# Block with gated convolution, differential attention and a fast-multiplied gated feed-forward

A Trainium2 kernel in Tile, and a series of changes to it. Each change is traced through the code, then its result is given.

The kernel streams weight chunks from HBM on the sync queue. It rounds each on ScalarE to a high part, takes the remainder as a low part on VectorE or by an accumulating DMA, and multiplies both on TensorE. Attention and the epilogues, the convolution's included, are Python generators that `resume()` advances one yield at a time, and the convolution's taps wait in `side`, so their instructions fall between the chunks. The feed-forward runs in three groups of 4, 4 and 3 column blocks; each `fast_block` mixes s units, which are seven-product fast multiplications, with plain g and u units. The products use eight PSUM banks, four from `acc` and four from `aux`. Tile orders everything through slots and semaphores, with `wh` and `wb` holding two tiles each and `lhi` and `llo` eight.

## The inputs

The reference program's inputs, by name, type and shape:

~~~text
x: float32 [1, 256, 2048]
norm1_g: float32 [1, 2048]
w_in: float32 [1, 2048, 5120]
q_norm_g: float32 [1, 128]
k_norm_g: float32 [1, 128]
lambda_q1: float32 [1, 128]
lambda_k1: float32 [1, 128]
lambda_q2: float32 [1, 128]
lambda_k2: float32 [1, 128]
subln_g: float32 [1, 256]
conv_w: float32 [1, 31, 1, 1024]
conv_b: float32 [1, 1024]
conv_ln_g: float32 [1, 1024]
conv_ln_b: float32 [1, 1024]
w_out: float32 [1, 2048, 2048]
norm2_g: float32 [1, 2048]
w_gate: float32 [1, 2048, 5632]
w_up: float32 [1, 2048, 5632]
w_down: float32 [1, 5632, 2048]
~~~

## The kernel

This version passes the check below. Parts that the changes do not touch are left out, as marked.

~~~python
import math
from collections import deque
from contextlib import ExitStack
import numpy as np
import concourse.bass as bass
import concourse.tile as tile
from concourse import mybir
from concourse.masks import make_identity
from concourse._compat import with_exitstack
F32 = mybir.dt.float32
F32R = mybir.dt.float32r
AF = mybir.ActivationFunctionType
ALU = mybir.AluOpType
AX = mybir.AxisListType
P = 128
D = 2048
S = 256
NM = S // P
CHUNK = 64
H = 4
DH = 128
E = 2 * DH
CC = 1024
NCT = CC // P
W = 31
FF = 5632
KD = D // P
N = 512
LINE = 128
EPS = 1e-6
LN_EPS = 1e-5
LAMBDA_INIT = 0.8 - 0.6 * math.exp(0.0)
THETA = 10000.0
MASKED = -1.0e30
ROWS = (("norm1_g", "g1", KD), ("norm2_g", "g2", KD), ("subln_g", "sg", 2),
        ("conv_b", "cb", NCT), ("conv_ln_g", "lg", NCT), ("conv_ln_b", "lb", NCT))
VECS = ("q_norm_g", "k_norm_g", "lambda_q1", "lambda_k1", "lambda_q2", "lambda_k2")
NR = sum(n for _, _, n in ROWS)
AT = {key: sum(n for _, _, n in ROWS[:i]) for i, (_, key, _) in enumerate(ROWS)}
NK = 2
WARM = 17
XLOADS = {0: range(0, 1), 1: range(1, 4), 3: range(4, 8), 5: range(8, 12), 7: range(12, 16)}
XSQUARES = 4
XWHOLE = 40
FIRST_CUTS = (1, 1)
OPENING = KD // NK + 1
CONV_TILES = 2
AHEAD = 2
RAW_BUFS = 5
AUX = 4
LAG = (1, 3, 3)
COPY_LAG = 2
HL_BUFS = 3
KTILE_US = 1.30
TAP_US = 0.396
CHAIN_US = 0.127
LO_US = 0.568
FGROUPS = (4, 4, 3)
HK = KD // 2
NS = 4
REST = [k for k in range(KD) if k % HK >= NS]
TWOS = [tuple(REST[i : i + 2]) for i in range(0, len(REST), 2)]
BY_DMA = dict(g=TWOS[:2], u=TWOS[1::2])
ORDER = "sggsggsuusuu"
FIRST_ORDER = "gsggsgsuusuu"
HD = N // P
NDS = (4, 4, 2)
DORDERS = {4: (ORDER, ORDER), 3: ("gguusggsuu", "gggsgsuuuu")}
HD_LAG = 3
DOWN_BY_DMA = {4: (dict(g=(0, 1), u=(1,)),) * 2, 3: (dict(g=(), u=()),) * 2}
Q1, Q6, Q7, Q5, Q2, Q4, Q3, QX = range(8)
PRODUCTS = ((Q6, 5, 1), (Q7, 6, 2), (Q5, 4, 3), (Q4, 3, 0), (Q1, 0, 5), (Q2, 1, 6), (Q3, 2, 4))
SUMMED = 4
HI_AHEAD, LO_AHEAD = 3, 2
PAIR_BUFS = 2
SILU_LAG = 1
FIRSTS = [sum(FGROUPS[: g + 1]) for g in range(len(FGROUPS))]
def rope_constants():
    inv = np.float32(THETA) ** (-np.arange(0, DH, 2, dtype=np.float32) / np.float32(DH))
    ang = np.arange(S, dtype=np.float32)[:, None] * inv[None, :].astype(np.float32)
    c, s = np.cos(ang), np.sin(ang)
    return np.ascontiguousarray(
        np.stack([np.concatenate([c, c], -1), np.concatenate([-s, s], -1)], 1).astype(np.float32)
    )
def w_in_columns():
    q, k, v, a, g = (np.arange(1024) + 1024 * i for i in range(5))
    c = CONV_TILES * P
    conv = [part[i : i + c] for i in range(0, CC, c) for part in (g, a)]
    return np.concatenate([*conv, k[:N], q[:N], k[N:], q[N:], v])
# ... lines 90 to 94 left out
):
    nc = tc.nc
    PSUM = bass.MemoryType.PSUM
    act, dve, pool, pe, sp = nc.scalar, nc.vector, nc.gpsimd, nc.tensor, nc.sync
    const = ctx.enter_context(tc.tile_pool(name="const", bufs=1))
    lhs = ctx.enter_context(tc.tile_pool(name="lhs", bufs=KD // 2))
    wp = ctx.enter_context(tc.tile_pool(name="wp", bufs=4))
    early = ctx.enter_context(tc.tile_pool(name="early", bufs=2))
    prestack = ExitStack()
    pre = prestack.enter_context(tc.tile_pool(name="pre", bufs=2))
    small = prestack.enter_context(tc.tile_pool(name="small", bufs=4))
    acc_ps = ctx.enter_context(tc.tile_pool(name="acc", bufs=4, space=PSUM))
    aux_ps = ctx.enter_context(tc.tile_pool(name="aux", bufs=AUX, space=PSUM))
    h = [pre.tile([P, D], F32, tag=f"h{m}", name=f"h{m}", bufs=1) for m in range(NM)]
    away = ctx.enter_context(tc.tile_pool(name="away", bufs=1, space=bass.MemoryType.DRAM))
    hd = [away.tile([P, D], F32, tag=f"hd{m}", name=f"hd{m}") for m in range(NM)]
    ident = const.tile([P, P], F32, tag="ident", name="ident")
    make_identity(nc, ident)
    neghalf = const.tile([P, 8], F32, tag="neghalf", name="neghalf")
    pool.memset(neghalf, -0.5)
    def warm_up(n):
        warm = aux_ps.tile([P, N], F32, tag="aux", name="ps_warm")
        for _ in range(n):
            pe.transpose(warm[:, :P], ident, ident)
    warm_up(WARM)
    cols = const.tile([P, NR], F32, tag="cols", name="cols")
    act.dma_start(out=cols, in_=gains)
    act.copy(small.tile([P, 8], F32, tag="rsq", name="first"), neghalf)
    def col(key, k):
        return cols[:, AT[key] + k : AT[key] + k + 1]
    cw = pre.tile([P, LINE * 2], F32, tag="cw", name="cw", bufs=1)[:, : NCT * W].rearrange("p (c w) -> p c w", c=NCT)
    gcs = {}
    neg_lam = const.tile([P, 1], F32, tag="neg_lam", name="neg_lam")
    rt = pre.tile([P, NM, 2, DH], F32, tag="vb", name="rt")
    gb = pre.tile([P, 2, DH], F32, tag="att", name="gb", bufs=4)
    lamv = pre.tile([P, 4, DH], F32, tag="vc", name="lamv")
    def late_loads():
        sp.dma_start(out=cw.rearrange("p c w -> p (c w)"), in_=conv_w)
        for t, v in ((gb, vecs[:2]), (lamv, vecs[2:])):
            sp.dma_start(out=t, in_=v.rearrange("(o v) d -> o v d", o=1).to_broadcast(list(t.shape)))
        sp.dma_start(out=rt, in_=rope.rearrange("(m p) c d -> p m c d", p=P))
    def late_constants():
# ... lines 137 to 143 left out
        for i, key in enumerate("qk"):
            for m in range(NM):
                t = pre.tile([P, 2, DH], F32, tag=f"gcs{key}{m}", name=f"gcs{key}{m}", bufs=1)
# ... lines 147 to 150 left out
        lp = pre.tile([P, 2, DH], F32, tag="att", name="lp", bufs=4)
# ... lines 152 to 155 left out
    ls = const.tile([P, 2], F32, tag="ls", name="ls")
    def negative_lambda():
        le = const.tile([P, 2], F32, tag="le", name="le")
        act.activation(le, ls, AF.Exp)
        pool.tensor_tensor(neg_lam, le[:, 1:2], le[:, 0:1], ALU.subtract)
        pool.tensor_scalar(neg_lam, neg_lam, 1.0, -LAMBDA_INIT, ALU.mult, ALU.add)
    def rsqrt_mean(dst, ss, n, eps):
        k = dst.shape[-1]
        t = small.tile([P, 8], F32, tag="rsq", name="rsq")
        pool.tensor_scalar(t[:, :k], ss, 1.0 / n, eps, ALU.mult, ALU.add)
        pool.tensor_tensor(dst, t[:, :k], neghalf[:, :k], ALU.pow)
    halves = {}
    def lhs_pair(pfx, k):
        if k % 2 == 0:
            halves[pfx] = lhs_two(pfx, k)
        return tuple(t[:, k % 2, :] for t in halves[pfx])
    def lhs_two(pfx, k):
        return tuple(lhs.tile([P, 2, S], F32R, tag=f"l{x}", name=f"{pfx}{x}{k}") for x in ("hi", "lo"))
    def split_scaled(pair, src, scale):
        hi, lo = pair
        act.activation(hi, src, AF.Copy, scale=scale)
        dve.scalar_tensor_tensor(lo, src, scale, hi.bitcast(F32), ALU.mult, ALU.subtract)
    running = []
    def start(gen):
        running.append(gen)
    def resume():
        chunks_done[0] += 1
        for g in list(running):
            if next(g, StopIteration) is StopIteration:
                running.remove(g)
    def lag(n):
        for _ in range(n):
            yield
    held = [0]
    def room(n, hold=0):
        while held[0] + n > AUX:
            yield
        held[0] += hold
# ... lines 194 to 196 left out
    def spend(us):
        credit[0] -= us
    def run_side():
        credit[0] = min(credit[0] + KTILE_US, KTILE_US)
        while side and credit[0] > 0:
            side_step()
    def side_step():
        two = side[:2]
        turn[0] += 1
        q = two[turn[0] % len(two)]
        spend(TAP_US if len(two) > 1 else TAP_US + CHAIN_US)
        q.popleft()()
        if not q:
            side.remove(q)
    chunks = []
    before = {}
    def block(w, cols, ks, xs, done=None, bkey=None, first=True, last=True, spare=False, cuts=()):
        ks = list(ks)
        cols = [(cols, N)] if isinstance(cols, int) else cols
# ... lines 216 to 227 left out
    def load_chunk(c):
        view = lambda t: t.rearrange("p (k n) -> p k n", n=c["width"])[:, : c["nk"]]
        c["view"] = view
        if c.get("spare_raw"):
            c["raw"] = view(early.tile([P, 4 * N], F32, tag="wb", name="raw")[:, : NK * N])
        else:
            c["raw"] = view(wp.tile([P, NK * N], F32, tag="raw", name="raw", bufs=RAW_BUFS))
        o = 0
        rows = c["w"].rearrange("(k p) n -> p k n", p=P)
        for col, n in c["cols"]:
            sp.dma_start(out=c["raw"][:, :, o : o + n], in_=rows[:, c["rows"], col : col + n])
            o += n
    def round_chunk(c):
        c["hi"] = c["view"](wp.tile([P, NK * N], F32R, tag="whi", name="whi", bufs=HL_BUFS))
        act.copy(c["hi"], c["raw"])
        if c["by_dma"]:
            c["lo"] = c["view"](wp.tile([P, NK * N], F32R, tag="wlo", name="wlo", bufs=HL_BUFS))
            act.activation(c["lo"], c["raw"], AF.Copy, scale=-1.0)
            pool.dma_start(out=c["lo"], in_=c["raw"].bitcast(F32R), accum_op=ALU.add)
    def split_chunk(c):
        if not c["by_dma"]:
            c["lo"] = c["view"](wp.tile([P, NK * N], F32R, tag="wlo", name="wlo", bufs=HL_BUFS))
            dve.tensor_tensor(c["lo"], c["raw"], c["hi"].bitcast(F32), ALU.subtract)
            spend(LO_US * c["nk"] * c["width"] / N)
    def operand(xs, k):
        while (pair := xs(k)) is None:
            while side:
                side_step()
            resume()
        return pair
    accs = {}
    def multiply(c):
        hi, lo = c["hi"], c["lo"]
        key = c["bkey"]
        if c["first"]:
            if c["spare"]:
# ... lines 264 to 266 left out
                accs[key] = [aux_ps.tile([P, N], F32, tag="aux", name="acc") for _ in range(NM)]
            else:
                accs[key] = [acc_ps.tile([P, N], F32, tag="acc", name="acc") for _ in range(NM)]
# ... lines 270 to 272 left out
        def first_half(m, j):
            ms = slice(m * P, (m + 1) * P)
            xhi, xlo = operand(c["xs"], c["k0"] + j)
            pe.matmul(ps[m], xhi[:, ms], hi[:, j, :], start=c["first"] and j == 0, stop=False)
            pe.matmul(ps[m], xlo[:, ms], hi[:, j, :], start=False, stop=False)
        def second_half(m, j):
            ms = slice(m * P, (m + 1) * P)
            xhi, _ = operand(c["xs"], c["k0"] + j)
            pe.matmul(ps[m], xhi[:, ms], lo[:, j, :], start=False, stop=c["last"] and j == nk - 1)
# ... lines 282 to 305 left out
        def load(k):
            if k not in loaded:
                loaded.add(k)
                if k in before:
                    before[k]()
                chunks[k]["load" if chunks[k].get("kind") != "s" else "fetch"](chunks[k])
        def split_next():
            chunks[j]["split"](chunks[j])
            split.add(j)
        ahead = [[k for k in which if k >= pairs[2]] for which in (raws, pairs)]
        place = [{k: a for a, k in enumerate(which)} for which in (raws, pairs)]
        def freed(side, t):
            which, bufs = ((raws, RAW_BUFS), (pairs, PAIR_BUFS))[side]
            if not ahead[side] or pairs[2] - 1 not in loaded:
                return None
            k = which[place[side][ahead[side][0]] - bufs]
            return k if k in split and (t >= k or not chunks[k]["by_dma"]) else None
        def load_freed(t):
            while True:
                ready = [(k, side) for side in range(2) if (k := freed(side, t)) is not None]
                if not ready:
                    return
                load(ahead[min(ready)[1]].pop(0))
# ... lines 329 to 354 left out
    rstd1 = [const.tile([P, 1], F32, tag=f"rstd1_{m}", name=f"rstd1_{m}") for m in range(NM)]
    eps1 = [const.tile([P, 1], F32, tag=f"eps1_{m}", name=f"eps1_{m}") for m in range(NM)]
    def square_sum(src, accum, **kw):
        junk = pre.tile([P, N], F32, tag="junk", name="junk", bufs=1)
        act.activation(junk[:, : src.shape[-1]], src, AF.Square, accum_out=accum, **kw)
    qkT = {key: pre.tile([P, 2 * H, S], F32, tag=f"{key}T", name=f"{key}T", bufs=1) for key in "qk"}
    def x_load(ks):
        half = qkT["qk"[ks[0] // 8]]
        sp.dma_start(out=half[:, ks[0] % 8 : ks[-1] % 8 + 1, :], in_=xt[:, ks[0] : ks[-1] + 1, :])
    def x_split(ks):
        for k in ks:
            xT[k] = lhs_pair("x", k)
            split_scaled(xT[k], qkT["qk"[k // 8]][:, k % 8, :], col("g1", k))
    def x_square(n):
        part = lambda i: qkT["qk"[i // 2]][:, i % 2 * XSQUARES : (i % 2 + 1) * XSQUARES, :]
        act.activation(part(n), part(n), AF.Square)
        if n:
            dve.tensor_tensor(part(0), part(0), part(n), ALU.add)
    def x_norm():
# ... lines 374 to 383 left out
        ps = aux_ps.tile([P, N], F32, tag="aux", name="ps_n")
# ... lines 385 to 387 left out
        ss = small.tile([P, NM], F32, tag="ss1", name="ss1")
# ... lines 389 to 396 left out
    NB = N // P
    HN = N // 2
    UP = NB * (S + W - 1)
    upad = [pre.tile([P, -(-UP // LINE) * LINE], F32, tag=f"upad{b}", name=f"upad{b}", bufs=1)[:, :UP].rearrange(
# ... lines 401 to 403 left out
    y = pre.tile([P, NCT, S], F32, tag="y", name="y", bufs=1)
    def glu_done(c0, nct, ps):
# ... lines 406 to 410 left out
        for m in range(NM):
            sig.append(pre.tile([P, HN], F32, tag="p1", name="sig"))
# ... lines 413 to 415 left out
        for m in range(NM):
            u = pre.tile([P, HN], F32, tag="wt", name="u", bufs=4)
# ... lines 418 to 422 left out
        pt = aux_ps.tile([P, 2, S], F32, tag="aux", name="ps_u")
# ... lines 424 to 433 left out
    def tap(k, ct):
        src = upad[ct // NB][:, ct % NB, k : k + S]
        wk = cw[:, ct, k : k + 1]
        dve.scalar_tensor_tensor(y[:, ct, :], src, wk, y[:, ct, :], ALU.mult, ALU.add)
        if k == W - 1:
            tapped[ct // NB] += 1
            if tapped[ct // NB] == NB:
                start(conv_back(ct // NB))
    tapped = [0, 0]
    ytok = {}
    stats = [small.tile([P, 2, dve.BN_STATS_DIM], F32, tag=f"stats{m}", name=f"stats{m}", bufs=1) for m in range(NM)]
    mixc = {}
    mixa = {}
    def conv_back(b):
# ... lines 448 to 450 left out
        for m in range(NM):
            pt = aux_ps.tile([P, N], F32, tag="aux", name="ps_y")
# ... lines 453 to 468 left out
        act.activation(small.tile([P, 8], F32, tag="rsq", name="first"), neghalf, AF.Silu)
        mv = small.tile([P, NM, 2], F32, tag="mv", name="mv")
        for m in range(NM):
            dve.bn_aggr(mv[:, m, :], stats[m].rearrange("p a b -> p (a b)"))
        lnr = small.tile([P, NM], F32, tag="lnr", name="lnr")
        rsqrt_mean(lnr, mv[:, :, 1], 1.0, LN_EPS)
        lnb = small.tile([P, NM], F32, tag="lnb", name="lnb")
# ... lines 476 to 482 left out
        for b in range(2):
            for t in range(NB // 2):
                yield from room(1)
                pt = aux_ps.tile([P, 2, S], F32, tag="aux", name="ps_ln")
# ... lines 487 to 490 left out
                for j in range(2):
                    ct = b * NB + 2 * t + j
                    z = pre.tile([P, S], F32, tag="p1", name="z")
                    act.activation(z, pt[:, j, :], AF.Silu, bias=col("lb", ct), scale=col("lg", ct))
                    hi = pre.tile([P, S], F32R, tag="mchi", name=f"mchi{ct}", bufs=NCT)
                    lo = pre.tile([P, S], F32R, tag="mclo", name=f"mclo{ct}", bufs=NCT)
# ... lines 497 to 501 left out
    v_sb = [pre.tile([P, H * E], F32, tag=f"v{m}", name=f"v{m}", bufs=1) for m in range(NM)]
    def qk_done(key, b, ps):
# ... lines 504 to 507 left out
        if key == "q":
            while not all((k, b, m) in placed for k in "qk" for m in range(NM)):
                yield
            if b == 0:
                negative_lambda()
            for hd in (2 * b, 2 * b + 1):
                start(attend_scores(hd))
                yield from lag(4)
    placed = set()
    def qk_rows(key, b, m, ps):
        G = N // DH
        spend(1.65)
        ss = small.tile([P, G], F32, tag="ssq", name="ssq")
        for j in range(G):
            square_sum(ps[:, j * DH : (j + 1) * DH], ss[:, j : j + 1], scale=DH ** -0.5)
        f = small.tile([P, G], F32, tag="f" + key, name="f" + key, bufs=4)
        pool.tensor_scalar(ss, ss, eps1[m], 1.0, ALU.add, ALU.mult)
        pool.tensor_tensor(f, ss, neghalf[:, :G], ALU.pow)
        if key == "q":
            fqs[b, m] = f
        yield from lag(LAG[0])
        t1 = pre.tile([P, G, DH], F32, tag="vb", name="t1")
        t2 = pre.tile([P, G, DH], F32, tag="vc", name="t2")
        tab = gcs[key, m]
        hd = DH // 2
        raw = ps.rearrange("p (g d) -> p g d", g=G)
        bc = lambda ap, n: ap.unsqueeze(1).to_broadcast([P, G, n])
        dve.tensor_tensor(t1, raw, bc(tab[:, 0, :], DH), ALU.mult)
        dve.tensor_tensor(t2[:, :, :hd], raw[:, :, hd:], bc(tab[:, 1, :hd], hd), ALU.mult)
        dve.tensor_tensor(t2[:, :, hd:], raw[:, :, :hd], bc(tab[:, 1, hd:], hd), ALU.mult)
        dve.tensor_tensor(t1, t1, t2, ALU.add)
        yield from lag(LAG[1])
        if key == "k":
            for j in range(G):
                act.activation(t1[:, j, :], t1[:, j, :], AF.Copy, scale=f[:, j : j + 1])
            yield from lag(LAG[2])
        yield from room(1, 1)
        pt = aux_ps.tile([P, G, P], F32, tag="aux", name="ps_qk")
        for j in range(G):
            pe.transpose(pt[:, j, :], t1[:, j, :], ident)
        yield from lag(COPY_LAG)
        held[0] -= 1
        act.copy(qkT[key][:, b * G : (b + 1) * G, m * P : (m + 1) * P], pt)
        placed.add((key, b, m))
    wTs = {}
    fqs = {}
    eps_s = small.tile([P, H, NM], F32, tag="eps_s", name="eps_s", bufs=1)
    def attend_scores(hd):
# ... lines 556 to 558 left out
        for m in range(NM):
            L = (m + 1) * P
            sc = aux_ps.tile([P, 2, S], F32, tag="aux", name="ps_s")
            for c in range(2):
                g = 2 * hd + c
                pe.matmul(sc[:, c, :L], qkT["q"][:, g, m * P : (m + 1) * P], qkT["k"][:, g, :L],
                          start=True, stop=True)
            scs.append(sc)
        yield from lag(3)
        nmxs, fs, prs, sms = [], [], [], []
        for m in range(NM):
            L = (m + 1) * P
            sc = scs[m]
            dve.memset(sc[:CHUNK, :, L - CHUNK : L], MASKED)
            nmx = small.tile([P, 2], F32, tag="nmx", name="nmx")
            dve.tensor_reduce(nmx, sc[:, :, :L], AX.X, ALU.max, negate=True)
            f = fqs[hd // 2, m][:, hd % 2 * 2 : hd % 2 * 2 + 2]
            dve.tensor_tensor(nmx, nmx, f, ALU.mult)
            nmxs.append(nmx)
            fs.append(f)
        spend(0.1)
        yield from lag(3)
        for m in range(NM):
            L = (m + 1) * P
            pr = pre.tile([P, 2, S], F32, tag="pr", name="pr", bufs=4)
            sm = small.tile([P, 2], F32, tag="sm", name="sm")
            for c in range(2):
                act.activation(pr[:, c, :L], scs[m][:, c, :L], AF.Exp, bias=nmxs[m][:, c : c + 1],
                               scale=fs[m][:, c : c + 1], accum_out=sm[:, c : c + 1])
            prs.append(pr)
            sms.append(sm)
        held[0] -= 2
        yield from lag(2)
        wts = []
        for m in range(NM):
            L = (m + 1) * P
            r = small.tile([P, 1], F32, tag="r", name="r")
            c = small.tile([P, 1], F32, tag="a1", name="c")
            dve.reciprocal(r, sms[m][:, 1:2])
            dve.scalar_tensor_tensor(c, sms[m][:, 0:1], neg_lam, r, ALU.mult, ALU.mult)
            wt = pre.tile([P, S], F32, tag="wt", name="wt", bufs=4)
            dve.scalar_tensor_tensor(wt[:, :L], prs[m][:, 1, :L], c, prs[m][:, 0, :L], ALU.mult, ALU.add)
            pool.tensor_scalar(eps_s[:, hd, m : m + 1], sms[m][:, 0:1], sms[m][:, 0:1], EPS, ALU.mult, ALU.mult)
            wts.append(wt)
        spend(0.3)
        spend(0.4)
        yield from lag(4)
        yield from room(1)
        pt = aux_ps.tile([P, 3, P], F32, tag="aux", name="ps_wt")
        pe.transpose(pt[:, 0, :], wts[0][:, :P], ident)
        pe.transpose(pt[:, 1, :], wts[1][:, :P], ident)
        pe.transpose(pt[:, 2, :], wts[1][:, P:], ident)
        wT = qkT["q"][:, 2 * hd : 2 * hd + 2, :].rearrange("p g s -> p (g s)")[:, : 3 * P].rearrange("p (k s) -> p k s", k=3)
        act.copy(wT, pt)
        wTs[hd] = wT
    def v_done(b, ps):
        yield
        for m in range(NM):
            act.activation(v_sb[m][:, b * N : (b + 1) * N], ps[m], AF.Copy, scale=rstd1[m])
        yield
        for hd in (2 * b, 2 * b + 1):
            start(attend_values(hd))
            yield
    def attend_values(hd):
        while hd not in wTs:
            yield
        wT = wTs.pop(hd)
        atts = []
        yield from room(1, 1)
        o = aux_ps.tile([P, NM, E], F32, tag="aux", name="ps_o")
        for m in range(NM):
            for k in range(m + 1):
                pe.matmul(o[:, m, :], wT[:, (0 if m == 0 else 1 + k), :], v_sb[k][:, hd * E : (hd + 1) * E],
                          start=k == 0, stop=k == m)
        yield
        ss = small.tile([P, NM], F32, tag="sso", name="sso")
        for m in range(NM):
            square_sum(o[:, m, :], ss[:, m : m + 1], scale=E ** -0.5)
        r = small.tile([P, NM], F32, tag="ro", name="ro")
        pool.tensor_tensor(ss, ss, eps_s[:, hd, :], ALU.add)
        pool.tensor_tensor(r, ss, neghalf[:, :NM], ALU.pow)
        yield from lag(2)
        for m in range(NM):
            at_ = pre.tile([P, E], F32, tag="att", name="att", bufs=4)
            act.activation(at_, o[:, m, :], AF.Copy, scale=r[:, m : m + 1])
            atts.append(at_)
        held[0] -= 1
        yield
        yield from room(1)
        pt = aux_ps.tile([P, 2, S], F32, tag="aux", name="ps_at")
# ... lines 649 to 651 left out
        for e in range(2):
            mixa[2 * hd + e] = lhs_pair("a", 2 * hd + e) if hd >= 2 else tuple(
                pre.tile([P, S], F32R, tag=t, name=t, bufs=4) for t in ("mahi", "malo"))
# ... lines 655 to 661 left out
    ss2 = [const.tile([P, 4], F32, tag=f"ss2_{m}", name=f"ss2_{m}") for m in range(NM)]
    rstd2s = const.tile([P, NM], F32, tag="rstd2", name="rstd2")
    rstd2 = [rstd2s[:, m : m + 1] for m in range(NM)]
    def out_done(n, ps):
# ... lines 666 to 671 left out
        for t in range(0, N // P, 2):
            k = n * (N // P) + t
            yield from room(1)
            pt = aux_ps.tile([P, 2, S], F32, tag="aux", name="ps_h")
            for i in range(2):
                for m in range(NM):
                    pe.transpose(pt[:, i, m * P : (m + 1) * P], h[m][:, (k + i) * P : (k + i + 1) * P], ident)
            if k % HK == 0:
                hn.append(early.tile([P, HK, S], F32, tag="wb", name="hn"))
            rows = hn[k // HK][:, k % HK : k % HK + 2, :]
            for i in range(2):
                act.activation(rows[:, i, :], pt[:, i, :], AF.Copy, scale=col("g2", k + i))
            hi, lo = lhs_two("h", k)
            act.copy(hi, rows)
            dve.tensor_tensor(lo, rows, hi.bitcast(F32), ALU.subtract)
            for i in range(2):
                hT[k + i] = (hi[:, i, :], lo[:, i, :])
            yield
        for m in range(NM):
            square_sum(h[m][:, cs], ss2[m][:, n : n + 1])
            pool.dma_start(out=hd[m][:, cs], in_=h[m][:, cs])
        if n == D // N - 1:
            yield
            ss = small.tile([P, NM], F32, tag="ssh", name="ssh")
# ... lines 696 to 701 left out
            ffn["pool"] = ctx.enter_context(tc.tile_pool(name="ffn", bufs=1))
            start(make_forms())
    ffn = {}
    actT = {}
    sil = {}
    def silu_done(ps):
        yield
        for m in range(NM):
            sil[m] = ffn["pool"].tile([P, N], F32, tag=f"sum{m}", name="sil")
            act.activation(sil[m], ps[m], AF.Silu, scale=rstd2[m])
    def up_done(j, ps):
        fp = ffn["pool"]
        aa = []
        for m in range(NM):
            a = fp.tile([P, N], F32, tag=f"sum{2 + m}", name="a")
            dve.scalar_tensor_tensor(a, ps[m], rstd2[m], sil[m], ALU.mult, ALU.mult)
            aa.append(a)
        yield from lag(4)
        yield from transposed(j, aa)
    def transposed(j, aa):
        last = j + 1 in FIRSTS and NDS[group_of(j)[0]] < HD
        b = j - group_of(j)[1]
        for t in range(N // P // 2):
            pool_, tag = (acc_ps, "acc") if last else (aux_ps, "aux")
            pt = pool_.tile([P, 2, S], F32, tag=tag, name="ps_a")
            for i in range(2):
                for m in range(NM):
                    c = (2 * t + i) * P
                    pe.transpose(pt[:, i, m * P : (m + 1) * P], aa[m][:, c : c + P], ident)
            g = group_of(j)[0]
            nd = NDS[g]
            if b < 2 and 2 * t < nd:
                if not b and not t:
                    raw_act[g] = ffn["pool"].tile([P, 2, nd, S], F32, tag="draw", name="raw_act")
                act.copy(raw_act[g][:, b, 2 * t : 2 * t + 2, :], pt)
                yield from lag(3 if last else 6)
                if b and 2 * t + 2 == nd:
                    start(make_down_forms(g))
                continue
            hi, lo = lhs_two("a", j * (N // P) + 2 * t)
            act.copy(hi, pt)
            yield from lag(1 if last else 2)
            dve.tensor_tensor(lo, pt, hi.bitcast(F32), ALU.subtract)
            for i in range(2):
                actT[j * (N // P) + 2 * t + i] = (hi[:, i, :], lo[:, i, :])
            yield from lag(1 if last else 3 if closing(j) else 4)
    def closing(j):
        return j + 1 in FIRSTS and NDS[group_of(j)[0]] == HD
    def group_of(j):
        j0 = 0
        for g, nb in enumerate(FGROUPS):
            if j < j0 + nb:
                return g, j0
            j0 += nb
    raw_act = {}
    down_forms = {}
    def make_down_forms(g):
        nd = NDS[g]
        gap = lambda: lag(5 if FGROUPS[g] == 4 else 2)
        raw = raw_act.pop(g)
        a11, a21 = (raw[:, 0, :, m * P : (m + 1) * P] for m in range(NM))
        a12, a22 = (raw[:, 1, :, m * P : (m + 1) * P] for m in range(NM))
        one = lambda tag, dt, name: lhs.tile([P, 4, P], dt, tag=tag, name=name)[:, :nd]
        hi = [one("lhi", F32R, "dhi") for _ in range(4)]
        lo = [one("llo", F32R, "dlo") for _ in range(4)]
        f4, f5, f6, f2 = (one(t, F32, "dsums") for t in ("lhi", "lhi", "llo", "llo"))
        act.copy(hi[0], a11)
        dve.scalar_tensor_tensor(f4, a21, -1.0, a22, ALU.mult, ALU.subtract)
        yield from gap()
        act.copy(hi[1], a12)
        dve.scalar_tensor_tensor(f5, f4, -1.0, a11, ALU.mult, ALU.subtract)
        yield from gap()
        act.activation(hi[2], a22, AF.Copy, scale=-1.0)
        dve.tensor_tensor(f6, a11, a21, ALU.subtract)
        yield from gap()
        hs = ffn["pool"].tile([P, 2, nd, P], F32R, tag="dhs", name="dhs")
        for i, f in ((0, f4), (1, f5)):
            act.copy(hs[:, i], f)
        dve.tensor_tensor(f2, a12, f5, ALU.subtract)
        yield from gap()
        act.copy(hi[3], f2)
        for i, a in ((0, a11), (1, a12)):
            dve.tensor_tensor(lo[i], a, hi[i].bitcast(F32), ALU.subtract)
            yield from gap()
        dve.scalar_tensor_tensor(lo[2], a22, -1.0, hi[2].bitcast(F32), ALU.mult, ALU.subtract)
        yield from gap()
        dve.tensor_tensor(lo[3], f2, hi[3].bitcast(F32), ALU.subtract)
        yield from gap()
        ls = ffn["pool"].tile([P, 4, nd, P], F32R, tag="draw", name="dls")
        act.copy(ls[:, 3], f6)
        for i, (f, h) in enumerate(((f4, hs[:, 0]), (f5, hs[:, 1]), (f6, ls[:, 3]))):
            dve.tensor_tensor(ls[:, i], f, h.bitcast(F32), ALU.subtract)
            if i:
                yield from gap()
        down_forms[g] = {f: (hi[i], lo[i]) for i, f in enumerate((0, 1, 3, 2))}
        down_forms[g].update({4: (hs[:, 0], ls[:, 0]), 5: (hs[:, 1], ls[:, 1]), 6: (ls[:, 3], ls[:, 2])})
    forms = {}
    def make_forms():
        fp = ffn["pool"]
        rep = fp.tile([P, S], F32, tag="sum1", name="rep")
        for m in range(NM):
            act.activation(rep[:, m * P : (m + 1) * P], ident, AF.Identity, bias=rstd2[m], scale=0.0)
        yield
        ps = aux_ps.tile([P, N], F32, tag="aux", name="ps_r")
# ... lines 806 to 808 left out
        rb = fp.tile([P, S], F32, tag="sum2", name="rb")
        act.copy(rb, ps[:, :S])
        yield
        for i in range(2):
            for k in range(0, HK, 4):
                t = hn[i][:, k : k + 4, :]
                dve.tensor_tensor(t, t, rb.unsqueeze(1).to_broadcast([P, 4, S]), ALU.mult)
                yield
        nr = HK - NS
        chi = fp.tile([P, 2 * nr, S], F32R, tag="chi", name="chi")
        clo = fp.tile([P, 2 * nr, S], F32R, tag="clo", name="clo")
# ... lines 820 to 829 left out
        fhi = fp.tile([P, 7, NS, P], F32R, tag="fhi", name="fhi")
        flo = fp.tile([P, 7, NS, P], F32R, tag="flo", name="flo")
        f = fp.tile([P, 7, NS, P], F32, tag="wh", name="sums", bufs=2)
# ... lines 833 to 851 left out
    def load_pair(c):
        c["b"] = early.tile([P, 4, N], F32, tag="wb", name="wb")
        for i, kind in enumerate("ug"):
            w, col = c["from"][kind]
            sp.dma_start(out=c["b"][:, 2 * i : 2 * i + 2, :],
                         in_=w.rearrange("(k p) n -> p k n", p=P)[:, c["rows"], col : col + N])
    def round_pair(c):
        fp = ffn["pool"]
        assert "pair" in forms
        b = c["b"]
        c["t"] = t = fp.tile([P, 4, N], F32, tag="wt", name="wt")
        c["hi"] = fp.tile([P, 7, N], F32R, tag="wh", name="wh", bufs=2)
        dve.tensor_tensor(t[:, 2:4], b[:, 1:3], b[:, 0:1].to_broadcast([P, 2, N]), ALU.subtract)
        dve.tensor_tensor(t[:, 1], b[:, 1], t[:, 3], ALU.add)
        dve.tensor_tensor(t[:, 0], t[:, 1], b[:, 3], ALU.subtract)
        act.copy(c["hi"][:, SUMMED:], b[:, 1:])
    def split_pair(c):
        act.copy(c["hi"][:, :SUMMED], c["t"])
        lob = ffn["pool"].tile([P, 7 - SUMMED, N], F32R, tag="wlb", name="wlb", bufs=2)
        lot = ffn["pool"].tile([P, SUMMED, N], F32R, tag="wlt", name="wlt", bufs=2)
        dve.tensor_tensor(lob, c["b"][:, 1:], c["hi"][:, SUMMED:].bitcast(F32), ALU.subtract)
        dve.tensor_tensor(lot, c["t"], c["hi"][:, :SUMMED].bitcast(F32), ALU.subtract)
        c["lo"] = [lot[:, i] for i in range(SUMMED)] + [lob[:, i] for i in range(7 - SUMMED)]
    def sum_bank(c, i):
        sums = c["sums"]
        if i not in sums:
            tag, pool_ = ("acc", acc_ps) if i < 4 else ("aux", aux_ps)
            sums[i] = pool_.tile([P, N], F32, tag=tag, name=f"q{i}")
        return sums[i]
# ... lines 881 to 895 left out
    def multiply_two(c):
# ... lines 897 to 903 left out
        def first_half(m):
            ms = slice(m * P, (m + 1) * P)
            ps = sum_bank(c, qs[m])
            pe.matmul(ps, xs[i][0][:, ms], hi[:, i, :], start=i == 0 and bool(c["first"].get(qs[m])), stop=False)
            pe.matmul(ps, xs[i][1][:, ms], hi[:, i, :], start=False, stop=False)
        def second_half(m):
            ms = slice(m * P, (m + 1) * P)
            for i in range(2):
                pe.matmul(sum_bank(c, qs[m]), xs[i][0][:, ms], lo[:, i, :], start=False,
                          stop=i == 1 and bool(c["last"].get(qs[m])))
        if c is chunks[-1]:
            for i in range(2):
# ... lines 916 to 918 left out
            for a in range(0, N, N // 2):
                cs = slice(a, a + N // 2)
                ps = acc_ps.tile([P, N], F32, tag="acc", name=f"qe{a}")[:, : N // 2]
                for i in range(2):
# ... lines 923 to 925 left out
                for i in range(2):
                    pe.matmul(ps, xs[i][0][:, P:], lo[:, i, cs], start=False, stop=i == 1)
                c["sums"]["ends"].append(ps)
        else:
            for i in range(2):
# ... lines 931 to 936 left out
        if c["done"]:
            start(c["done"](c["sums"]))
    def fast_block(order, pairs, twos, sources, operands, half, whole, by_dma=dict(g=(), u=())):
        units, sums = [], {}
        left = dict(s=list(pairs), g=list(twos), u=list(twos))
        for kind in order:
            what = left[kind].pop(0)
            c = dict(kind=kind, sums=sums, done=None, first={}, last={}, rows=what["rows"], **operands)
            if kind == "s":
                c.update(p=what["p"], fetch=load_pair, by_dma=False, round=round_pair, split=split_pair, multiply=multiply_pair,
                         uses=[q for q, _, _ in PRODUCTS])
                c["from"] = sources
            else:
                w, col = sources[kind]
                c.update(ks=what["ks"], w=w, nk=2, width=N, cols=[(col, N)], by_dma=what["k"] in by_dma[kind],
                         load=load_chunk, round=round_chunk, split=split_chunk, multiply=multiply_two,
                         uses=(Q3, QX) if kind == "u" else (Q2, Q4))
            units.append(c)
        assert not any(left.values())
        for q in range(8):
            users = [c for c in units if q in c["uses"]]
            users[0]["first"][q] = users[-1]["last"][q] = True
        [c for c in units if c["kind"] != "u"][-1]["done"] = half
        units[-1].update(done=whole, prompt=True)
        chunks.extend(units)
    def gate_up_block(j):
        fast_block(ORDER if j > 1 else FIRST_ORDER, [dict(p=p, rows=slice(p, p + HK + 1, HK)) for p in range(NS)],
                   [dict(ks=ks, rows=slice(ks[0], ks[1] + 1, ks[1] - ks[0]), k=ks) for ks in TWOS],
                   dict(g=(w_gate, j * N), u=(w_up, j * N)),
                   dict(pairs=lambda: forms.get("pair"), plain=lambda k: forms["plain"][k]),
                   products_done, lambda sums: block_done(j, sums),
                   BY_DMA if j > 1 and j not in FIRSTS else dict(g=(), u=BY_DMA["u"]))
    def down_pass(g, j0, nb):
        k0 = j0 * HD
        nd = NDS[g]
        ks = [k for k in range(nb * HD) if k >= 2 * HD or k % HD >= nd]
        twos = [dict(ks=(k0 + a, k0 + b), rows=slice(k0 + a, k0 + b + 1, b - a), k=i)
                for i, (a, b) in enumerate(zip(ks[::2], ks[1::2]))]
        for i, order in enumerate(DORDERS[nb]):
            n = 2 * i
            end = {}
            fast_block(order, [dict(p=p, rows=slice(k0 + p, k0 + p + HD + 1, HD)) for p in range(nd)], twos,
                       dict(g=(w_down, n * N), u=(w_down, (n + 1) * N)),
                       dict(pairs=lambda: down_forms.get(g), plain=actT.get),
                       lambda sums, n=n, end=end: down_half(g, n, sums, end),
                       lambda sums, n=n, end=end: down_whole(g, n, sums, end), DOWN_BY_DMA[nb][i])
    halfway = {}
    def bank_sums(q):
        w1, u2, u3, w4 = (ffn["pool"].tile([P, N], F32, tag=f"sum{i}", name=f"sum{i}") for i in range(4))
        act.copy(w1, q[Q1])
        yield
        dve.tensor_tensor(u2, q[Q6], w1, ALU.add)
        dve.tensor_tensor(u3, q[Q7], u2, ALU.add)
        dve.tensor_tensor(w4, q[Q5], u3, ALU.add)
        dve.tensor_tensor(u2, q[Q5], u2, ALU.add)
        dve.tensor_tensor(w1, q[Q2], w1, ALU.add)
        dve.tensor_tensor(u3, q[Q4], u3, ALU.add)
        return (w1, u3), (u2, w4)
    def products_done(q):
        g, u = yield from bank_sums(q)
        halfway.update(u=u)
        yield from lag(SILU_LAG)
        for t in g:
            act.activation(t, t, AF.Silu)
        halfway.update(g=g)
    def block_done(j, q):
        while "u" not in halfway:
            yield
        u = halfway.pop("u")
        for m, i in enumerate((Q3, QX)):
            dve.tensor_tensor(u[m], q[i], u[m], ALU.add)
        while "g" not in halfway:
            yield
        g = halfway.pop("g")
        for m in range(NM):
            dve.tensor_tensor(u[m], u[m], g[m], ALU.mult)
        yield from lag(6 if closing(j) else 4)
        yield from transposed(j, u)
    hend = []
    def at_end(g, n):
        return g == len(FGROUPS) - 1 and n + 2 == D // N
    def fetch_end():
        t = ffn["pool"].tile([P, 7, NS, P], F32, tag="fhi", name="hend")
        t = t.rearrange("p a b c -> p (a b c)")
        for m in range(NM):
            hend.append(t[:, m * 2 * N : (m + 1) * 2 * N])
            sp.dma_start(out=hend[m], in_=hd[m][:, D - 2 * N :])
    def down_half(g, n, q, end):
        gs, us = yield from bank_sums(q)
        if not at_end(g, n):
            end.update(us=us)
            yield from lag(HD_LAG)
        for m in range(NM):
            cs = slice(n * N, (n + 1) * N)
            if not at_end(g, n):
                pool.dma_start(out=hd[m][:, cs], in_=gs[m], accum_op=ALU.add)
            else:
                dve.tensor_tensor(hend[m][:, :N], hend[m][:, :N], gs[m], ALU.add)
# ... lines 1035 to 1039 left out
        end.update(us=us)
    def down_whole(g, n, q, end):
        while "us" not in end:
            yield
# ... lines 1044 to 1091 left out
    def last_row_but_one(q):
        yield
        dve.tensor_tensor(hend[1][:, N:], hend[1][:, N:], q[QX], ALU.add)
# ... lines 1095 to 1100 left out
    def opening(i):
        def begin():
            if i in XLOADS:
                x_load(XLOADS[i])
            x_split(chunks[i]["ks"])
            if not i:
                start(x_norm())
        return begin
    def x_whole():
        for m in range(NM):
            sp.dma_start(out=h[m], in_=x[m * P : (m + 1) * P, :])
# ... lines 1112 to 1116 left out
_FLAT = {"x": (S, D), "xt": None, "w_in": (D, 5120), "conv_w": (W, CC), "w_out": (D, D), "w_gate": (D, FF),
         "w_up": (D, FF), "w_down": (FF, D)}
def kernel(**inputs):
# ... lines 1120 to 1130 left out
    for name, a in given.items():
        a = np.ascontiguousarray(a)
        arrays[f"in_{name}_dram"] = a
        args.append(nc.dram_tensor(f"in_{name}_dram", a.shape, mybir.dt.from_np(a.dtype), kind="ExternalInput").ap())
    args.append(nc.dram_tensor("out_0_dram", (S, D), F32, kind="ExternalOutput").ap())
# ... lines 1136 to 1140 left out
~~~

## The check

Each version is built for the chip and then run in the instruction-level simulator with its race detector on. The run must end, and the outputs must be finite and agree with the reference within bounds. A version can fail by a data race (a PSUM bank conflict among them), a semaphore race, a deadlock, NaN or inf, wrong values, a read of memory that it has not written, or a refusal by the build. The simulator fills memory that was never written with NaN and refuses most reads of bytes that still belong to an earlier tile. Tile gives a tile its slot at its first write; tiles of one tag take their slots in the order in which the code first writes them, while other ready work may be reordered; a deadlock over slots is found when the kernel is built.

## Change 1, to the kernel above

~~~diff
--- before.py
+++ after.py
@@ -64,10 +64,10 @@
 ORDER = "sggsggsuusuu"
 FIRST_ORDER = "gsggsgsuusuu"
 HD = N // P
-NDS = (4, 4, 2)
-DORDERS = {4: (ORDER, ORDER), 3: ("gguusggsuu", "gggsgsuuuu")}
+NDS = (4, 4, 3)
+DORDERS = {4: (ORDER, ORDER), 3: ("gsussgguu", "ggsgssuuu")}
 HD_LAG = 3
-DOWN_BY_DMA = {4: (dict(g=(0, 1), u=(1,)),) * 2, 3: (dict(g=(), u=()),) * 2}
+DOWN_BY_DMA = {4: (dict(g=(0, 1), u=(1,)),) * 2, 3: (dict(g=(), u=()), dict(g=(0,1), u=(0,)))}
 Q1, Q6, Q7, Q5, Q2, Q4, Q3, QX = range(8)
 PRODUCTS = ((Q6, 5, 1), (Q7, 6, 2), (Q5, 4, 3), (Q4, 3, 0), (Q1, 0, 5), (Q2, 1, 6), (Q3, 2, 4))
 SUMMED = 4
@@ -733,9 +733,18 @@
             if b < 2 and 2 * t < nd:
                 if not b and not t:
                     raw_act[g] = ffn["pool"].tile([P, 2, nd, S], F32, tag="draw", name="raw_act")
-                act.copy(raw_act[g][:, b, 2 * t : 2 * t + 2, :], pt)
+                end = min(2 * t + 2, nd)
+                act.copy(raw_act[g][:, b, 2 * t : end, :], pt[:, : end - 2 * t])
+                if end < 2 * t + 2:
+                    if not b:
+                        odd[g] = lhs_two("a", j * (N // P) + end)
+                    hi, lo = (x[:, b] for x in odd[g])
+                    act.copy(hi, pt[:, 1])
+                    yield from lag(2)
+                    dve.tensor_tensor(lo, pt[:, 1], hi.bitcast(F32), ALU.subtract)
+                    actT[j * (N // P) + end] = (hi, lo)
                 yield from lag(3 if last else 6)
-                if b and 2 * t + 2 == nd:
+                if b and end == nd:
                     start(make_down_forms(g))
                 continue
             hi, lo = lhs_two("a", j * (N // P) + 2 * t)
@@ -754,6 +763,7 @@
                 return g, j0
             j0 += nb
     raw_act = {}
+    odd = {}
     down_forms = {}
     def make_down_forms(g):
         nd = NDS[g]
~~~

The change raises the last group's `NDS` to three pairs, stores each block's leftover tile in a shared `odd` pair, and gives its down passes the orders "gsussgguu" and "ggsgssuuu" with some low parts by DMA. Two things are to be checked: whether the last block's `ps_a` tiles get `acc` slots before `sum_bank` claims them all, and whether two `wh` buffers suffice for closely spaced s units.

`FIRSTS` ends in 11 and `NDS` 3 is below `HD` 4, so block 10 takes its two `ps_a` tiles from `acc_ps`, four slots. `block_done` delays them by `lag(4)`, and only the g at position 0 precedes the first s unit, so both are written by the `resume()` calls made while position 1 awaits `down_forms`. They come first: Q6 and Q7 take the other two slots, and Q5 must wait until `act.copy(hi, pt)` has read a `ps_a`.

The s units stand at 1, 3 and 4. With `HI_AHEAD` 3, position 4 is rounded before position 1 multiplies. Its `act.copy(c["hi"][:, SUMMED:], b[:, 1:])` wants a third `wh` tile; positions 1 and 3 hold both slots.

The Trainium skill, "PSUM — Partial Sum Buffer", says that ScalarE's queue is strict FIFO. The `ps_a` copies stand behind the `wh` copy, which waits for position 1's matmuls, which stop at Q5, which waits for the `ps_a` copies. The circle is a deadlock.

Verdict: it deadlocks.

Result: the version deadlocked.

~~~text
DeadlockException: Deadlock detected!
Tile wh_8361 (needed by I-8365, InstTensorCopy from kernel.py::877) is waiting for a slot of tag 'wh' (without tag= or offset=, a tile's tag is its name) of pool 'ffn' (bufs=2); all of that tag's slots are held by wh_8261, wh_8329.
Tile wb_8416 (needed by I-8417, InstDMACopy from kernel.py::866) is waiting for a slot of tag 'wb' (without tag= or offset=, a tile's tag is its name) of pool 'early' (bufs=2); all of that tag's slots are held by wb_8299, wb_8357.
Tile q3_8393 (needed by I-8394, InstMatmult from kernel.py::898) is waiting for a slot of tag 'acc' of pool 'acc' (bufs=4); all of that tag's slots are held by ps_a_8367, ps_a_8376, q1_8384, q2_8388.
If the tiles on a line above must be live at the same time, raise bufs= for their tag or give some of them another tag.
[cut]
~~~

## Change 2, to the kernel above

~~~diff
--- before.py
+++ after.py
@@ -64,10 +64,11 @@
 ORDER = "sggsggsuusuu"
 FIRST_ORDER = "gsggsgsuusuu"
 HD = N // P
-NDS = (4, 4, 2)
-DORDERS = {4: (ORDER, ORDER), 3: ("gguusggsuu", "gggsgsuuuu")}
+NDS = (4, 4, 3)
+PASS_PAIRS = ((4, 4), (4, 4), (2, 3))
+DORDERS = {4: (ORDER, ORDER), 3: ("gguusggsuu", "gsgsgsuuu")}
 HD_LAG = 3
-DOWN_BY_DMA = {4: (dict(g=(0, 1), u=(1,)),) * 2, 3: (dict(g=(), u=()),) * 2}
+DOWN_BY_DMA = {4: (dict(g=(0, 1), u=(1,)),) * 2, 3: (dict(g=(), u=()), dict(g=(0,1), u=(0,)))}
 Q1, Q6, Q7, Q5, Q2, Q4, Q3, QX = range(8)
 PRODUCTS = ((Q6, 5, 1), (Q7, 6, 2), (Q5, 4, 3), (Q4, 3, 0), (Q1, 0, 5), (Q2, 1, 6), (Q3, 2, 4))
 SUMMED = 4
@@ -733,11 +734,14 @@
             if b < 2 and 2 * t < nd:
                 if not b and not t:
                     raw_act[g] = ffn["pool"].tile([P, 2, nd, S], F32, tag="draw", name="raw_act")
-                act.copy(raw_act[g][:, b, 2 * t : 2 * t + 2, :], pt)
-                yield from lag(3 if last else 6)
-                if b and 2 * t + 2 == nd:
+                end = min(2 * t + 2, nd)
+                act.copy(raw_act[g][:, b, 2 * t : end, :], pt[:, : end - 2 * t])
+                if 2 * t + 2 <= PASS_PAIRS[g][0]:
+                    yield from lag(3 if last else 6)
+                if b and end == nd:
                     start(make_down_forms(g))
-                continue
+                if 2 * t + 2 <= PASS_PAIRS[g][0]:
+                    continue
             hi, lo = lhs_two("a", j * (N // P) + 2 * t)
             act.copy(hi, pt)
             yield from lag(1 if last else 2)
@@ -968,11 +972,11 @@
                    BY_DMA if j > 1 and j not in FIRSTS else dict(g=(), u=BY_DMA["u"]))
     def down_pass(g, j0, nb):
         k0 = j0 * HD
-        nd = NDS[g]
-        ks = [k for k in range(nb * HD) if k >= 2 * HD or k % HD >= nd]
-        twos = [dict(ks=(k0 + a, k0 + b), rows=slice(k0 + a, k0 + b + 1, b - a), k=i)
-                for i, (a, b) in enumerate(zip(ks[::2], ks[1::2]))]
         for i, order in enumerate(DORDERS[nb]):
+            nd = PASS_PAIRS[g][i]
+            ks = [k for k in range(nb * HD) if k >= 2 * HD or k % HD >= nd]
+            twos = [dict(ks=(k0 + a, k0 + b), rows=slice(k0 + a, k0 + b + 1, b - a), k=i)
+                    for i, (a, b) in enumerate(zip(ks[::2], ks[1::2]))]
             n = 2 * i
             end = {}
             fast_block(order, [dict(p=p, rows=slice(k0 + p, k0 + p + HD + 1, HD)) for p in range(nd)], twos,
~~~

The change computes three pairs of down forms for the last group but uses two in its first pass and three in its second, through `PASS_PAIRS`, with a new order and DMA splits for the second pass. Two things are to be checked: whether every tile that either pass reads through `actT` or `down_forms` is written, and whether the `lhi` and `llo` slots can serve `make_down_forms` and `transposed` together.

Pass 1 takes two pairs, so its plain tiles are 2, 3, 6, 7 and 8 to 11 of the group; pass 2 takes three and reads 3, 7 and 8 to 11. In blocks 8 and 9 the step t = 1 copies tile 2 into `raw_act`. Then `2 * t + 2 <= PASS_PAIRS[g][0]` compares 4 with 2 and fails, so the step goes on to `lhs_two` and stores tiles 2 and 3 in `actT`. Block 10 stores four. `raw_act` gets indices 0, 1 and 2 from both blocks, so all three-wide forms are written; pass 1 uses p = 0 and 1.

`lhi` has eight slots for ten first writes: one pair each from blocks 8 and 9, `hi[0]` to `hi[3]`, `f4`, `f5`, and two from block 10. `f4` and `f5` return after the `ls` loop; `llo` counts alike with `f6` and `f2`. `make_down_forms` starts after the `lag(6)` of block 9's t = 0, the resume in which the passing kernel starts it. The sequence of slot requests is therefore unchanged, and it fits.

Verdict: it passes the check.

Result: the version passed the check.

## Change 3, on top of change 2

~~~diff
--- before.py
+++ after.py
@@ -66,7 +66,7 @@
 HD = N // P
 NDS = (4, 4, 3)
 PASS_PAIRS = ((4, 4), (4, 4), (2, 3))
-DORDERS = {4: (ORDER, ORDER), 3: ("gguusggsuu", "gsgsgsuuu")}
+DORDERS = {4: (ORDER, ORDER), 3: ("gguusggsuu", "ggsgsusuu")}
 HD_LAG = 3
 DOWN_BY_DMA = {4: (dict(g=(0, 1), u=(1,)),) * 2, 3: (dict(g=(), u=()), dict(g=(0,1), u=(0,)))}
 Q1, Q6, Q7, Q5, Q2, Q4, Q3, QX = range(8)
~~~

The change reorders the last group's second down pass from "gsgsgsuuu" to "ggsgsusuu", so one u unit now precedes the last s unit. Two things are to be checked: whether the `first` and `last` flags of `Q3` and `QX` still fall on those banks' outermost matmuls, and whether `down_half` frees the `acc` banks that the final chunk's `qe` tiles need, with two u units left.

The flags come from `users[0]` and `users[-1]`, so they follow the order. Q3 is used by s and u: its first user is the s at position 2, its last the u at 8. QX is used by u only: 5 first, 7 last, by `before_last`, since the final chunk puts that half in its `qe` tiles. The other six banks end at the s at position 6, the last unit that is not u, which therefore carries `half`; `bank_sums` reads exactly those six. A u before the last s opens QX and adds to a Q3 already opened, so no accumulation is restarted.

The final chunk's `qe` tiles need two of four `acc` slots, held by Q1, Q6, Q7 and Q5. `bank_sums` reads them by one `act.copy(w1, q[Q1])` and VectorE adds. Position 7 takes no `acc` bank. With `HI_AHEAD` 3 the last rounding is issued before position 5 multiplies, and the third `wh`, for position 6, behind position 2's matmuls, so no slot wait on ScalarE depends on position 8. `bank_sums` reads nothing that 7 or 8 writes; the slots return while TensorE waits.

Verdict: it passes the check.

Result: the version passed the check.

## Change 4, to the kernel above

~~~diff
--- before.py
+++ after.py
@@ -64,10 +64,10 @@
 ORDER = "sggsggsuusuu"
 FIRST_ORDER = "gsggsgsuusuu"
 HD = N // P
-NDS = (4, 4, 2)
-DORDERS = {4: (ORDER, ORDER), 3: ("gguusggsuu", "gggsgsuuuu")}
+NDS = (4, 4, 3)
+DORDERS = {4: (ORDER, ORDER), 3: ("gussgsguu", "ggsgssuuu")}
 HD_LAG = 3
-DOWN_BY_DMA = {4: (dict(g=(0, 1), u=(1,)),) * 2, 3: (dict(g=(), u=()),) * 2}
+DOWN_BY_DMA = {4: (dict(g=(0, 1), u=(1,)),) * 2, 3: (dict(g=(), u=()), dict(g=(0,1), u=(0,)))}
 Q1, Q6, Q7, Q5, Q2, Q4, Q3, QX = range(8)
 PRODUCTS = ((Q6, 5, 1), (Q7, 6, 2), (Q5, 4, 3), (Q4, 3, 0), (Q1, 0, 5), (Q2, 1, 6), (Q3, 2, 4))
 SUMMED = 4
@@ -733,9 +733,18 @@
             if b < 2 and 2 * t < nd:
                 if not b and not t:
                     raw_act[g] = ffn["pool"].tile([P, 2, nd, S], F32, tag="draw", name="raw_act")
-                act.copy(raw_act[g][:, b, 2 * t : 2 * t + 2, :], pt)
+                end = min(2 * t + 2, nd)
+                act.copy(raw_act[g][:, b, 2 * t : end, :], pt[:, : end - 2 * t])
+                if end < 2 * t + 2:
+                    if not b:
+                        odd[g] = lhs_two("a", j * (N // P) + end)
+                    hi, lo = (x[:, b] for x in odd[g])
+                    act.copy(hi, pt[:, 1])
+                    yield from lag(2)
+                    dve.tensor_tensor(lo, pt[:, 1], hi.bitcast(F32), ALU.subtract)
+                    actT[j * (N // P) + end] = (hi, lo)
                 yield from lag(3 if last else 6)
-                if b and 2 * t + 2 == nd:
+                if b and end == nd:
                     start(make_down_forms(g))
                 continue
             hi, lo = lhs_two("a", j * (N // P) + 2 * t)
@@ -754,6 +763,7 @@
                 return g, j0
             j0 += nb
     raw_act = {}
+    odd = {}
     down_forms = {}
     def make_down_forms(g):
         nd = NDS[g]
~~~

The change raises the last group's `NDS` to three, collects leftover tiles in an `odd` pair, and orders its down passes "gussgsguu" and "ggsgssuuu", the second partly split by DMA. Two things are to be checked: whether the third s unit's `wh` tile can get a slot while the first awaits `down_forms`, and whether the last block's `ps_a` tiles precede the `acc` banks of `sum_bank`.

The s units stand at 2, 3 and 5. With `HI_AHEAD` 3, position 5 is rounded before position 2 multiplies, and positions 2 and 3 hold both `wh` slots. Its `act.copy(c["hi"][:, SUMMED:], b[:, 1:])` can start only when position 2's seven products are done. The Trainium skill, "TensorE: Matmul & The Clock Gate", gives ScalarE a strict FIFO queue, and the kernel runs under `tc.manual_schedule()`, so every ScalarE instruction issued while position 2 awaits `down_forms` stands behind this copy.

`block_done` of block 10 passes `lag(4)`, after which `transposed` writes one `ps_a`, and the second two resumes later. Only a g and a u lie between block 10 and position 2, so the second is written during that wait, ahead of the products. Its `act.copy(hi, pt)` is behind the `wh` copy.

`acc` has four slots. Even if the first `ps_a` has been read and has left, the unread second one, Q6, Q7 and Q5 fill them. Q1, the fifth product, needs one more. Q1 waits for the `ps_a` copy, that for the `wh` copy, and that for position 2's products, Q1 among them: a deadlock.

Verdict: it deadlocks.

Result: the version deadlocked.

~~~text
DeadlockException: Deadlock detected!
Tile wh_8390 (needed by I-8394, InstTensorCopy from kernel.py::877) is waiting for a slot of tag 'wh' (without tag= or offset=, a tile's tag is its name) of pool 'ffn' (bufs=2); all of that tag's slots are held by wh_8291, wh_8329.
Tile wb_8435 (needed by I-8436, InstDMACopy from kernel.py::866) is waiting for a slot of tag 'wb' (without tag= or offset=, a tile's tag is its name) of pool 'early' (bufs=2); all of that tag's slots are held by wb_8325, wb_8357.
Tile q0_8420 (needed by I-8421, InstMatmult from kernel.py::898) is waiting for a slot of tag 'acc' of pool 'acc' (bufs=4); all of that tag's slots are held by ps_a_8396, q1_8404, q2_8408, q3_8413.
If the tiles on a line above must be live at the same time, raise bufs= for their tag or give some of them another tag.
[cut]
~~~

## Change 5, to the kernel above

~~~diff
--- before.py
+++ after.py
@@ -64,10 +64,10 @@
 ORDER = "sggsggsuusuu"
 FIRST_ORDER = "gsggsgsuusuu"
 HD = N // P
-NDS = (4, 4, 2)
-DORDERS = {4: (ORDER, ORDER), 3: ("gguusggsuu", "gggsgsuuuu")}
+NDS = (4, 4, 3)
+DORDERS = {4: (ORDER, ORDER), 3: ("gssusgguu", "ggsgssuuu")}
 HD_LAG = 3
-DOWN_BY_DMA = {4: (dict(g=(0, 1), u=(1,)),) * 2, 3: (dict(g=(), u=()),) * 2}
+DOWN_BY_DMA = {4: (dict(g=(0, 1), u=(1,)),) * 2, 3: (dict(g=(), u=()), dict(g=(0,1), u=(0,)))}
 Q1, Q6, Q7, Q5, Q2, Q4, Q3, QX = range(8)
 PRODUCTS = ((Q6, 5, 1), (Q7, 6, 2), (Q5, 4, 3), (Q4, 3, 0), (Q1, 0, 5), (Q2, 1, 6), (Q3, 2, 4))
 SUMMED = 4
@@ -733,9 +733,18 @@
             if b < 2 and 2 * t < nd:
                 if not b and not t:
                     raw_act[g] = ffn["pool"].tile([P, 2, nd, S], F32, tag="draw", name="raw_act")
-                act.copy(raw_act[g][:, b, 2 * t : 2 * t + 2, :], pt)
+                end = min(2 * t + 2, nd)
+                act.copy(raw_act[g][:, b, 2 * t : end, :], pt[:, : end - 2 * t])
+                if end < 2 * t + 2:
+                    if not b:
+                        odd[g] = lhs_two("a", j * (N // P) + end)
+                    hi, lo = (x[:, b] for x in odd[g])
+                    act.copy(hi, pt[:, 1])
+                    yield from lag(2)
+                    dve.tensor_tensor(lo, pt[:, 1], hi.bitcast(F32), ALU.subtract)
+                    actT[j * (N // P) + end] = (hi, lo)
                 yield from lag(3 if last else 6)
-                if b and 2 * t + 2 == nd:
+                if b and end == nd:
                     start(make_down_forms(g))
                 continue
             hi, lo = lhs_two("a", j * (N // P) + 2 * t)
@@ -754,6 +763,7 @@
                 return g, j0
             j0 += nb
     raw_act = {}
+    odd = {}
     down_forms = {}
     def make_down_forms(g):
         nd = NDS[g]
~~~

The change gives the last group three pairs, keeps its leftover tiles in an `odd` pair, and orders its down passes "gssusgguu" and "ggsgssuuu", the second with some DMA splits. Two things are to be checked: whether `transposed` obtains `acc` slots for the last block before the early s units hold all four, and whether the `wh`, `wlb` and `wlt` buffers, two each, allow three s units among four.

Block 10 has j + 1 = 11 in `FIRSTS` and `NDS` 3 under `HD` 4, so `transposed` draws its two tiles from `acc`, bufs=4. After `block_done`'s `lag(4)` they are written by the resumes of position 1, which awaits `down_forms`; only one g precedes it. They obtain slots, and so do Q6 and Q7. Q5, the third product, needs one that `act.copy(hi, pt)` must first release.

The s units stand at 1, 2 and 4. `wlb` and `wlt` are written by `split_pair`, two chunks ahead, so the third of each is asked for after position 1's matmuls are issued. `wh` is written by `round_pair`, three ahead: position 4's `act.copy(c["hi"][:, SUMMED:], b[:, 1:])` is issued before them, while positions 1 and 2 hold both slots.

ScalarE is strict FIFO (the Trainium skill, "PSUM — Partial Sum Buffer"). Its head waits for position 1 to finish with `wh`; position 1 waits at Q5 for a `ps_a` slot; the copies that free it are behind that head. Nothing can move.

Verdict: it deadlocks.

Result: the version deadlocked.

~~~text
DeadlockException: Deadlock detected!
Tile wh_8361 (needed by I-8365, InstTensorCopy from kernel.py::877) is waiting for a slot of tag 'wh' (without tag= or offset=, a tile's tag is its name) of pool 'ffn' (bufs=2); all of that tag's slots are held by wh_8261, wh_8303.
Tile wb_8416 (needed by I-8417, InstDMACopy from kernel.py::866) is waiting for a slot of tag 'wb' (without tag= or offset=, a tile's tag is its name) of pool 'early' (bufs=2); all of that tag's slots are held by wb_8299, wb_8333.
Tile q3_8393 (needed by I-8394, InstMatmult from kernel.py::898) is waiting for a slot of tag 'acc' of pool 'acc' (bufs=4); all of that tag's slots are held by ps_a_8367, ps_a_8376, q1_8384, q2_8388.
If the tiles on a line above must be live at the same time, raise bufs= for their tag or give some of them another tag.
[cut]
~~~

## Change 6, to the kernel above

This one passes the check and is taken as given; a later change starts from it.

~~~diff
--- before.py
+++ after.py
@@ -64,10 +64,10 @@
 ORDER = "sggsggsuusuu"
 FIRST_ORDER = "gsggsgsuusuu"
 HD = N // P
-NDS = (4, 4, 2)
-DORDERS = {4: (ORDER, ORDER), 3: ("gguusggsuu", "gggsgsuuuu")}
+NDS = (4, 4, 3)
+DORDERS = {4: (ORDER, ORDER), 3: ("sgussgguu", "gsgsgsuuu")}
 HD_LAG = 3
-DOWN_BY_DMA = {4: (dict(g=(0, 1), u=(1,)),) * 2, 3: (dict(g=(), u=()),) * 2}
+DOWN_BY_DMA = {4: (dict(g=(0, 1), u=(1,)),) * 2, 3: (dict(g=(), u=()), dict(g=(0,1), u=(0,)))}
 Q1, Q6, Q7, Q5, Q2, Q4, Q3, QX = range(8)
 PRODUCTS = ((Q6, 5, 1), (Q7, 6, 2), (Q5, 4, 3), (Q4, 3, 0), (Q1, 0, 5), (Q2, 1, 6), (Q3, 2, 4))
 SUMMED = 4
@@ -733,9 +733,18 @@
             if b < 2 and 2 * t < nd:
                 if not b and not t:
                     raw_act[g] = ffn["pool"].tile([P, 2, nd, S], F32, tag="draw", name="raw_act")
-                act.copy(raw_act[g][:, b, 2 * t : 2 * t + 2, :], pt)
+                end = min(2 * t + 2, nd)
+                act.copy(raw_act[g][:, b, 2 * t : end, :], pt[:, : end - 2 * t])
+                if end < 2 * t + 2:
+                    if not b:
+                        odd[g] = lhs_two("a", j * (N // P) + end)
+                    hi, lo = (x[:, b] for x in odd[g])
+                    act.copy(hi, pt[:, 1])
+                    yield from lag(2)
+                    dve.tensor_tensor(lo, pt[:, 1], hi.bitcast(F32), ALU.subtract)
+                    actT[j * (N // P) + end] = (hi, lo)
                 yield from lag(3 if last else 6)
-                if b and 2 * t + 2 == nd:
+                if b and end == nd:
                     start(make_down_forms(g))
                 continue
             hi, lo = lhs_two("a", j * (N // P) + 2 * t)
@@ -754,6 +763,7 @@
                 return g, j0
             j0 += nb
     raw_act = {}
+    odd = {}
     down_forms = {}
     def make_down_forms(g):
         nd = NDS[g]
~~~

## Change 7, on top of change 6

~~~diff
--- before.py
+++ after.py
@@ -65,9 +65,9 @@
 FIRST_ORDER = "gsggsgsuusuu"
 HD = N // P
 NDS = (4, 4, 3)
-DORDERS = {4: (ORDER, ORDER), 3: ("sgussgguu", "gsgsgsuuu")}
+DORDERS = {4: (ORDER, ORDER), 3: ("guusgsgsu", "ggsgssuuu")}
 HD_LAG = 3
-DOWN_BY_DMA = {4: (dict(g=(0, 1), u=(1,)),) * 2, 3: (dict(g=(), u=()), dict(g=(0,1), u=(0,)))}
+DOWN_BY_DMA = {4: (dict(g=(0, 1), u=(1,)),) * 2, 3: (dict(g=(), u=()), dict(g=(0, 1), u=(0,)))}
 Q1, Q6, Q7, Q5, Q2, Q4, Q3, QX = range(8)
 PRODUCTS = ((Q6, 5, 1), (Q7, 6, 2), (Q5, 4, 3), (Q4, 3, 0), (Q1, 0, 5), (Q2, 1, 6), (Q3, 2, 4))
 SUMMED = 4
~~~

The change reorders the last group's down passes to "guusgsgsu" and "ggsgssuuu"; its edit to `DOWN_BY_DMA` is only spacing. Two things are to be checked: whether the second u unit's operands in `actT` can be produced before any s unit takes the `acc` banks, and whether the second pass's three s units can obtain `wh` and `wb` slots in the order they are first written.

The second u is at position 2 and reads tiles 8 and 9, `actT` 40 and 41. Its operand loop calls `resume()` until block 10's first `ps_a` has been copied and its low part stored. The first s is at 3, so no bank of this pass has touched `acc` yet. One `lag(1)` then separates the second `ps_a`, which the resume between position 2's two halves writes. Ahead of its copy ScalarE has position 5's rounding, the second s of the pass, and two `wh` slots hold 3 and 5. The third, at 7, is rounded at position 4, behind position 3's matmuls.

In pass 2 the s units stand at 2, 4 and 5. `freed` allows the third `wb` load once position 2 is in `split`, two chunks before it multiplies. The third `wh` is asked for before position 2 multiplies and waits for it. Position 2's own copies, the forms and pass 1's `act.copy(w1, q[Q1])`, issued after position 7 with a u and two g units following, are all earlier on ScalarE, so the slot returns.

Verdict: it passes the check.

Result: the version passed the check.

## Change 8, on top of change 2

~~~diff
--- before.py
+++ after.py
@@ -66,7 +66,7 @@
 HD = N // P
 NDS = (4, 4, 3)
 PASS_PAIRS = ((4, 4), (4, 4), (2, 3))
-DORDERS = {4: (ORDER, ORDER), 3: ("gguusggsuu", "gsgsgsuuu")}
+DORDERS = {4: (ORDER, ORDER), 3: ("gguusggsuu", "ggsgssuuu")}
 HD_LAG = 3
 DOWN_BY_DMA = {4: (dict(g=(0, 1), u=(1,)),) * 2, 3: (dict(g=(), u=()), dict(g=(0,1), u=(0,)))}
 Q1, Q6, Q7, Q5, Q2, Q4, Q3, QX = range(8)
~~~

The change reorders the last group's second down pass from "gsgsgsuuu" to "ggsgssuuu", leaving the first pass and the DMA splits alone. Two things are to be checked: whether the third s unit's `wh` slot can be freed by the first s unit's matmuls without a circular wait, and whether `raw` and `wlo` slots free in time with two DMA-split g units opening the pass.

Pass 2 has its s units at 2, 4 and 5. With `HI_AHEAD` 3, position 5 is rounded before position 2 multiplies, so its `act.copy(c["hi"][:, SUMMED:], b[:, 1:])` waits with 2 and 4 holding both `wh` slots. Position 2 needs nothing behind it: its rounding and split were issued three and two chunks ahead, pass 1 already used the forms, and `act.copy(w1, q[Q1])`, which empties Q1, follows pass 1's position 7, with four chunks in between. Block 10's `ps_a` tiles fed pass 1. No circle forms.

The g units at 0 and 1 get `by_dma`, so `round_chunk` writes their `wlo`. Pass 1 ends in two u units, and with the first g they hold all three `wlo` slots when the second g is rounded. That write waits for the earlier u, whose high and low parts were issued before it and whose operands pass 1's g units already read. `raw` has five slots, and `freed` reloads a DMA-split one only when `t >= k`, after the multiply has reached that chunk. Every other wait traced here points backwards in the code.

Verdict: it passes the check.

Result: the version passed the check.

## Change 9, to the kernel above

~~~diff
--- before.py
+++ after.py
@@ -564,18 +564,15 @@
                 pe.matmul(sc[:, c, :L], qkT["q"][:, g, m * P : (m + 1) * P], qkT["k"][:, g, :L],
                           start=True, stop=True)
             scs.append(sc)
-        yield from lag(3)
-        nmxs, fs, prs, sms = [], [], [], []
+        yield from lag(2)
+        nmxs, prs, sms = [], [], []
         for m in range(NM):
             L = (m + 1) * P
             sc = scs[m]
             dve.memset(sc[:CHUNK, :, L - CHUNK : L], MASKED)
             nmx = small.tile([P, 2], F32, tag="nmx", name="nmx")
             dve.tensor_reduce(nmx, sc[:, :, :L], AX.X, ALU.max, negate=True)
-            f = fqs[hd // 2, m][:, hd % 2 * 2 : hd % 2 * 2 + 2]
-            dve.tensor_tensor(nmx, nmx, f, ALU.mult)
             nmxs.append(nmx)
-            fs.append(f)
         spend(0.1)
         yield from lag(3)
         for m in range(NM):
@@ -584,7 +581,7 @@
             sm = small.tile([P, 2], F32, tag="sm", name="sm")
             for c in range(2):
                 act.activation(pr[:, c, :L], scs[m][:, c, :L], AF.Exp, bias=nmxs[m][:, c : c + 1],
-                               scale=fs[m][:, c : c + 1], accum_out=sm[:, c : c + 1])
+                               accum_out=sm[:, c : c + 1])
             prs.append(pr)
             sms.append(sm)
         held[0] -= 2
~~~

The change removes the factor `f` from the score maximum and from the `scale` of the softmax `Exp` in `attend_scores`, and shortens the preceding lag from three to two. Two things are to be checked: whether the scores in `sc` already carry the query normalization held in `fqs`, and whether the earlier `nmx` writes keep the order of `small` slots free of deadlock.

`fqs[b, m]` is `f`, the power −0.5 of the mean square of each query row plus `eps1`, per head part. In `qk_rows` the rotated rows `t1` come from the raw `ps`, and only the branch `if key == "k":` multiplies them by `f[:, j : j + 1]`. For q the unscaled `t1` is transposed into `qkT["q"]`. The matmul into `sc` therefore yields scores with normalized keys and raw queries, and the query factor entered the scores only through the removed `scale=fs[m][:, c : c + 1]`, with the removed product of `nmx` and `f` to match it in the bias. `Exp` now works on scores divided by `f`, a different temperature in every row; softmax is unchanged by a shift, not by a factor. The bias is still the negated row maximum, so the result stays finite.

`nmx` has four `small` slots and each head writes two, read by `Exp` after a `lag(3)`; `f` was a slice of an existing tile and took none. The shorter lag is the same for every head and changes no order within the tag, so the kernel likely ends. It ends with wrong attention weights and disagrees with the reference.

Verdict: it gives wrong values.

Result: the version gave wrong values.

~~~text
output 0 (1, 256, 2048): relative error 9.444e-02 (under 2e-2 is asked for); farthest at (0, 1, 680): -5.309811592102051 for 9.763632774353027
~~~
